# A change to a kernel

A Trainium2 kernel in Tile. Each change is traced through the code before it is run; then its result is given, and at the end why.

## The inputs

From the reference program:

~~~python
D_MODEL = 1024
BATCH = 1
SEQ = 1024
DEPTH = 1
A_HEADS = 4
A_DK = 128
A_DV = 128
A_CHUNK = 64
A_QK_W = A_HEADS * A_DK
A_V_W = A_HEADS * A_DV
B_HEADS = 8
B_KV_GROUPS = 2
B_HPG = B_HEADS // B_KV_GROUPS
B_HEAD_DIM = 64
B_Q_W = B_HEADS * B_HEAD_DIM
B_KV_W = B_KV_GROUPS * B_HEAD_DIM
CMP_LEN = 32
CMP_STRIDE = 16
CMP_HIDDEN = 256
SEL_LEN = 64
SEL_TOPK = 16
WINDOW = 512
Q_BLOCK = 128
FORCE_SCORE = 1e4
NEG = -1e30
ROPE_THETA = 500000.0
ROT_DIM = B_HEAD_DIM // 4
D_FF = 4 * D_MODEL
EPS = 1e-6
IN_SIZES = [A_QK_W, A_QK_W, A_V_W, A_V_W,
            B_Q_W, 6 * B_KV_W, 3 * B_HEADS,
            2 * D_MODEL]
N_IN = int(sum(IN_SIZES))
SPLIT_POINTS = [int(v) for v in np.cumsum(IN_SIZES)[:-1]]
kernel_name = "hgrn2_nsa_gated_hybrid"
_drawn_inputs = setup_inputs
def setup_inputs(seed: int = 0) -> dict:
    key = jax.random.key(seed)
    ks = jax.random.split(key, 20)
    f32 = jnp.float32
    def nrm(k, shape, scale):
        return jax.random.normal(k, shape, f32) * scale
    L = DEPTH
    x = jax.random.normal(ks[0], (BATCH, SEQ, D_MODEL), f32)
    offsets = jax.random.randint(ks[1], (BATCH, 1), 0, 2048, dtype=jnp.int32)
    positions = (offsets + jnp.arange(SEQ, dtype=jnp.int32)[None, :]).astype(jnp.int32)
    return {
        "x": x,
        "positions": positions,
        "norm1_g": 1.0 + nrm(ks[2], (L, D_MODEL), 0.02),
        "w_in": nrm(ks[3], (L, D_MODEL, N_IN), D_MODEL ** -0.5),
        "lb_param": nrm(ks[4], (L + 1, A_QK_W), 0.1),
        "hgrn_norm_g": 1.0 + nrm(ks[5], (L, A_DV), 0.02),
        "cmp_pe_k": nrm(ks[6], (L, CMP_LEN, B_HEAD_DIM), 0.1),
        "cmp_pe_v": nrm(ks[7], (L, CMP_LEN, B_HEAD_DIM), 0.1),
        "cmp_w1_k": nrm(ks[8], (L, CMP_LEN * B_HEAD_DIM, CMP_HIDDEN), (CMP_LEN * B_HEAD_DIM) ** -0.5),
        "cmp_w2_k": nrm(ks[9], (L, CMP_HIDDEN, B_HEAD_DIM), CMP_HIDDEN ** -0.5),
        "cmp_w1_v": nrm(ks[10], (L, CMP_LEN * B_HEAD_DIM, CMP_HIDDEN), (CMP_LEN * B_HEAD_DIM) ** -0.5),
        "cmp_w2_v": nrm(ks[11], (L, CMP_HIDDEN, B_HEAD_DIM), CMP_HIDDEN ** -0.5),
        "w_br_a": nrm(ks[12], (L, A_V_W, D_MODEL), A_V_W ** -0.5),
        "w_br_b": nrm(ks[13], (L, B_Q_W, D_MODEL), B_Q_W ** -0.5),
        "w_out": nrm(ks[14], (L, D_MODEL, D_MODEL), D_MODEL ** -0.5),
        "norm2_g": 1.0 + nrm(ks[15], (L, D_MODEL), 0.02),
        "w_ff1": nrm(ks[16], (L, D_MODEL, D_FF), D_MODEL ** -0.5),
        "w_ff2": nrm(ks[17], (L, D_FF, D_MODEL), D_FF ** -0.5),
        "final_g": 1.0 + nrm(ks[18], (D_MODEL,), 0.02),
    }
def setup_inputs(seed=0):
    import zlib
    import numpy as np
    out = dict(_drawn_inputs(seed))
    spreads = {}
    factors = {'norm1_g': 3.763,
     'hgrn_norm_g': 7.164,
     'cmp_pe_k': 8.0,
     'cmp_pe_v': 23.318,
     'norm2_g': 11.029,
     'final_g': 8.482}
    for name, (base, spread) in spreads.items():
        noise = np.random.default_rng([zlib.crc32(name.encode()), seed]).standard_normal(out[name].shape)
        drawn = base * np.exp(spread * noise) if base else spread * noise
        out[name] = __import__('jax').numpy.asarray(drawn.astype(out[name].dtype))
    for name, factor in factors.items():
        out[name] = (out[name] * factor).astype(out[name].dtype)
    return out
~~~

## The kernel

This version passes the check below. Parts that the changes do not touch are left out, as marked.

~~~python
import math
from contextlib import ExitStack
import concourse.bass as bass
import concourse.tile as tile
from concourse import mybir
from concourse._compat import with_exitstack
from concourse.masks import make_identity
F32 = mybir.dt.float32
F32R = mybir.dt.float32r
BF = mybir.dt.bfloat16
I32 = mybir.dt.int32
AF = mybir.ActivationFunctionType
OP = mybir.AluOpType
AX = mybir.AxisListType
PSUM = bass.MemoryType.PSUM
T = 1024
D = 1024
NT = T // 128
KT = D // 128
FF = 4096
EPS = 1e-6
NEG = -1e30
NH = 8
NC_ = 63
NS4 = 32
CH = 2
LAG = 3
INV_FREQ = [1.0, 0.1939227432012558, 0.03760603070259094, 0.007292664609849453,
            0.0014142135623842478, 0.00027424818836152554, 5.3182957344688475e-05,
            1.0313385246263351e-05]
C_AQ, C_AF, C_AI, C_AG, C_BQ, C_KV, C_BG, C_MG = 0, 512, 1024, 1536, 2048, 2560, 3328, 3352
def split_const(v, bits=12):
    parts = []
    r = v
    for _ in range(3):
        e = math.floor(math.log2(abs(r)))
        s = 2.0 ** (e - bits + 1)
        p = math.floor(r / s) * s
        parts.append(p)
        r -= p
    parts.append(r)
    return parts
def fb(ap):
    return ap.bitcast(F32)
@with_exitstack
def tile_hybrid_block(ctx, tc, x, positions, norm1_g, w_in, lb_param, hgrn_norm_g, pe_k, pe_v,
# ... lines 47 to 49 left out
    consts = ctx.enter_context(tc.tile_pool(name="consts", bufs=1))
    act = ctx.enter_context(tc.tile_pool(name="act", bufs=1))
    sl4 = ctx.enter_context(tc.tile_pool(name="sl4", bufs=1))
    small = ctx.enter_context(tc.tile_pool(name="small", bufs=1))
    ps = ctx.enter_context(tc.tile_pool(name="ps", bufs=1, space=PSUM))
    dram = ctx.enter_context(tc.tile_pool(name="dram", bufs=1, space=bass.MemoryType.DRAM))
    upper = ctx.enter_context(ExitStack())
    attc = upper.enter_context(tc.tile_pool(name="attc", bufs=1))
    x2 = x[0]
    w_in2 = w_in[0]
    def psA(name="psA"):
        return ps.tile([128, 1024], F32, name=name, tag="A", bufs=2)
    def psB(name="psB"):
        return ps.tile([128, 512], F32, name=name, tag="B", bufs=4)
    def s4(dt=F32, name="s4"):
        return sl4.tile([128, 1024], dt, name=name, tag="s4", bufs=NS4)
    def a8(name="a8"):
        return act.tile([128, 4, 512], F32R, name=name, tag="a8", bufs=8)
    bg = []
    clock = [0.0]
    def pump(ns):
        clock[0] += ns
        for e in list(bg):
            while e[1] <= clock[0]:
                try:
                    lag = next(e[0])
                except StopIteration:
                    bg.remove(e)
                    break
                e[1] = clock[0] + lag
    def spawn(gen, delay=0.0):
        e = [gen, clock[0] + delay]
        bg.append(e)
        return e
    def drain(e):
        while e in bg:
            try:
                next(e[0])
            except StopIteration:
                bg.remove(e)
    xtiles = {}
    def load_x(t):
        xt = s4(name="xt")
        nc.sync.dma_start(xt, x2[t * 128:(t + 1) * 128, :])
        xtiles[t] = xt
    def load_row(src):
        g = s4(name="grow")
        nc.sync.dma_start(g, src.broadcast_to([128, D]))
        return g
    class Stream:
        def __init__(self, load, ahead):
            self.specs, self.raw, self.hl = [], {}, {}
            self.i, self.nl, self.nsp, self.stop = 0, 0, 0, 10 ** 9
            self.load, self.ahead, self.k = load, ahead, 0
        def add(self, srcs, shape):
            self.specs.append((srcs if isinstance(srcs, list) else [srcs], shape))
        def ensure(self, nl, nsp):
            last = min(len(self.specs), self.stop)
            while self.nl < min(nl, last):
                srcs, shape = self.specs[self.nl]
                n = shape[0] * shape[1]
                raw = s4(name="wraw")[:, :n].rearrange("p (a b) -> p a b", a=shape[0])
                c = 0
                for src in srcs:
                    w = src.shape[-1]
                    nc.sync.dma_start(raw[:, :, c:c + w], src)
                    c += w
                self.raw[self.nl] = raw
                self.nl += 1
            while self.nsp < min(nsp, self.nl):
                raw = self.raw.pop(self.nsp)
                shape = self.specs[self.nsp][1]
                n = shape[0] * shape[1]
                hi = s4(F32R, name="whi")[:, :n].rearrange("p (a b) -> p a b", a=shape[0])
                lo = s4(F32R, name="wlo")[:, :n].rearrange("p (a b) -> p a b", a=shape[0])
                nc.scalar.copy(hi, raw)
                self.k += 1
                eng = nc.gpsimd if self.k % 3 == 0 else nc.vector
                eng.tensor_tensor(lo, raw, fb(hi), op=OP.subtract)
                self.hl[self.nsp] = (hi, lo)
                self.nsp += 1
        def get(self):
            i = self.i
            self.i += 1
            self.ensure(i + 1 + self.load, i + 1 + self.ahead)
            return self.hl.pop(i)
    W = Stream(4, 2)
    def w_cols(w, c0, n, k0=0, k=KT):
        return w[k0 * 128:(k0 + k) * 128, c0:c0 + n].rearrange("(a p) c -> p a c", p=128)
    vg_w = w_in2[:, C_AI:C_AI + 1024].rearrange("(a p) (i c) -> p a i c", p=128, i=2)
    def add_vg(h):
        for i in range(2):
            W.add([vg_w[:, i * 4:(i + 1) * 4, e, h * 128:(h + 1) * 128] for e in range(2)], (4, 256))
    def add_f(h):
        W.add(w_cols(w_in2, C_AF + h * 128, 128), (KT, 128))
    def add_q(h):
        W.add(w_cols(w_in2, C_AQ + h * 128, 128), (KT, 128))
    def add_mg(ct):
        W.add(w_cols(w_in2, C_MG + ct * 128, 128), (KT, 128))
    def add_t(w, c0, n=512):
        for i in range(4):
            W.add(w_cols(w, c0, n, k0=2 * i, k=2), (2, n))
    add_vg(0)
    add_f(0)
    add_q(0)
    def add_vg2(h):
        for i in range(4):
            W.add([vg_w[:, i * 2:(i + 1) * 2, e, h * 128:(h + 2) * 128] for e in range(2)], (2, 512))
    for h in range(1, 4):
        add_f(h)
        add_q(h)
        if h == 1:
            add_vg(h)
        elif h == 2:
            add_vg2(h)
    for k0, k in ((0, 3), (3, 3), (6, 2)):
        W.add([w_cols(w_in2, C_KV, 256, k0=k0, k=k), w_cols(w_in2, C_BG, 24, k0=k0, k=k)], (k, 280))
    ZSEQ = [("m", 0), ("m", 1)]
    for ct in range(4):
        ZSEQ += [("z", ct), ("m", ct + 2)]
    ZSEQ += [("m", 6), ("m", 7)] + [("z", ct) for ct in range(4, 8)]
    for kind, ct in ZSEQ:
        if kind == "m":
            add_mg(ct)
        elif ct % 2 == 0:
            W.add(w_cols(w_br_a[0], ct * 128, 256, k=4), (4, 256))
    n_q = len(W.specs)
    for th in range(2):
        add_t(w_in2, C_KV + 256)
        add_t(w_in2, C_BQ)
    n_before_merge = len(W.specs)
    for th in range(2):
        for i in range(4):
            W.add(w_cols(w_br_b[0], i * 256, 256, k=4), (4, 256))
        for dh in range(2):
            add_t(w_out[0], dh * 512)
    W.stop = n_q
    nc.scalar.preload_act_table_set("natural_log_exp_and_others")
    grow = s4(name="grow")[:1]
    nc.sync.dma_start(grow, norm1_g)
    load_x(0)
    W.ensure(2, 0)
    for t in range(1, 4):
        load_x(t)
    ident = consts.tile([128, 128], F32)
    make_identity(nc, ident)
    mhalf = consts.tile([128, 8], F32)
    nc.vector.memset(mhalf, -0.5)
    ones = consts.tile([1, 128], F32)
    nc.vector.memset(ones, 1.0)
    pgb = psA("pgb")
    for i in range(2):
        nc.tensor.matmul(pgb[:, i * 512:(i + 1) * 512], ones, grow[:, i * 512:(i + 1) * 512], start=True, stop=True)
    def mm3(o, l, r, start, stop):
        nc.tensor.matmul(o, l[0], r[0], start=start, stop=False)
        nc.tensor.matmul(o, l[0], r[1], start=False, stop=False)
        nc.tensor.matmul(o, l[1], r[0], start=False, stop=stop)
    def rms_scale(src, scr, n):
        st = small.tile([128, 2], F32, name="st", tag="st", bufs=6)
        nc.scalar.activation(scr, src, AF.Square, accum_out=st[:, 0:1])
        nc.gpsimd.tensor_scalar(st[:, 0:1], st[:, 0:1], 1.0 / n, EPS, op0=OP.mult, op1=OP.add)
        nc.gpsimd.tensor_tensor(st[:, 1:2], st[:, 0:1], mhalf[:, 0:1], op=OP.pow)
        return st[:, 1:2]
    def transposed(src, t, dst):
        sl = slice((t % 4) * 128, (t % 4 + 1) * 128)
        for q in range(2):
            pt = psB("pt")
            for j in range(4):
                kt = q * 4 + j
                nc.tensor.transpose(pt[:, j * 128:(j + 1) * 128], src[:, kt * 128:(kt + 1) * 128], ident)
            p3 = pt.rearrange("p (a c) -> p a c", a=4)
            hi, lo = dst[q]
            nc.scalar.copy(hi[:, :, sl], p3)
            nc.vector.tensor_tensor(lo[:, :, sl], p3, fb(hi[:, :, sl]), op=OP.subtract)
    XT = [[(a8("xh"), a8("xl")) for _ in range(2)] for _ in range(2)]
    def X_mov(kt, th):
        hi, lo = XT[th][kt // 4]
        return hi[:, kt % 4, :], lo[:, kt % 4, :]
    def X_st(kt, t):
        sl = slice((t % 4) * 128, (t % 4 + 1) * 128)
        hi, lo = XT[t // 4][kt // 4]
        return hi[:, kt % 4, sl], lo[:, kt % 4, sl]
    def gemm_T(w, o=None):
        o = o or psA("gT")
        for th in range(2):
            for kt in range(KT):
                mm3(o[:, th * 512:(th + 1) * 512], (w[0][:, kt, :], w[1][:, kt, :]), X_mov(kt, th),
                    kt == 0, kt == KT - 1)
                if kt % 4 == 3:
                    pump(2600)
        return o
    def sigmoid(dst, src, tmp):
        nc.scalar.activation(tmp, src, AF.Exp, scale=-1.0)
        nc.scalar.activation(tmp, tmp, AF.Ln, bias=1.0)
        nc.scalar.activation(dst, tmp, AF.Exp, scale=-1.0)
    Q, SG, VG = {}, {}, {}
    yaT = {}
    XN = {}
    def norm1(t):
        xt = xtiles.pop(t)
        XN[t] = s4(name="xn")
        rs = rms_scale(xt, XN[t], D)
        nc.vector.scalar_tensor_tensor(XN[t], xt, rs, pgb, op0=OP.mult, op1=OP.mult)
# ... lines 253 to 275 left out
    def proj_vg(h, prologue=False):
        if prologue:
            norm1(0)
            W.ahead = 0
        wvg = [W.get(), W.get()]
        if prologue:
            transposed(XN.pop(0), 0, XT[0])
            norm1(1)
            W.ahead = 2
        for tp in range(4):
            vg_pair(h, tp, wvg, prologue)
    def proj_vg2(h):
        wvg = [W.get() for _ in range(4)]
        for t in range(NT):
            pv = psB("pv")
# ... lines 291 to 307 left out
    def proj_f(h):
        pf = gemm_T(W.get())
        SG[h] = s4(name="sg")
        sigmoid(SG[h], pf, SG[h])
    def proj_q(h):
        pq = gemm_T(W.get())
        Q[h] = s4(name="qT")
        nc.scalar.copy(Q[h], pq)
    proj_vg(0, prologue=True)
    hng = attc.tile([128, 128], F32)
# ... lines 318 to 324 left out
    posi = attc.tile([8, 128], I32)
    nc.sync.dma_start(posi, positions[0].rearrange("(a p) -> a p", p=128))
    posf = attc.tile([8, 128], F32)
    nc.vector.tensor_copy(posf, posi)
    cols = attc.tile([128, 72], F32)
# ... lines 330 to 339 left out
    MAGIC = 1.5 * 2.0 ** 23
    trig = attc.tile([128, 2, 8, 8], F32)
# ... lines 342 to 370 left out
    lbc = attc.tile([128, 4], F32)
    nc.vector.tensor_tensor(lbc, lbe[:, 0], lbs, op=OP.mult)
    omc = attc.tile([128, 4], F32)
    nc.vector.tensor_scalar(omc, lbc, -1.0, 1.0, op0=OP.mult, op1=OP.add)
    nomc = attc.tile([128, 4], F32)
    nc.vector.tensor_scalar(nomc, omc, -1.0, None, op0=OP.mult)
    identb = attc.tile([128, 128], BF)
# ... lines 378 to 380 left out
    diag = attc.tile([128, 128], BF)
# ... lines 382 to 384 left out
    far = attc.tile([128, 128], BF)
# ... lines 386 to 388 left out
    cmask = attc.tile([128, 8, 64], BF)
    cvalid = attc.tile([128, 64], F32)
# ... lines 391 to 398 left out
    evod = attc.tile([128, 2, 128], F32R)
# ... lines 400 to 403 left out
    scan0 = attc.tile([128, 512], F32)
    nc.gpsimd.memset(scan0, 1.0)
    nc.gpsimd.memset(scan0.rearrange("p (a c) -> p a c", a=8)[:, :, 0:1], 0.0)
    def hgrn(h):
        S = None
        st = []
        for q4 in range(2):
# ... lines 411 to 419 left out
            cc = small.tile([128, 3, 4], F32, name="cc", tag="cc", bufs=2)
# ... lines 421 to 424 left out
            ec = small.tile([128, 3, 4], F32, name="ec", tag="ec", bufs=2)
# ... lines 426 to 430 left out
            nc.vector.tensor_tensor(kd, kd, ep, op=OP.mult)
            sigmoid(gs, vg[:, 1], gs)
            nc.gpsimd.tensor_tensor(gs, gs, vg[:, 1], op=OP.mult)
            nc.gpsimd.tensor_tensor(gs, gs, hng[:, None, :].to_broadcast([128, 4, 128]), op=OP.mult)
# ... lines 435 to 456 left out
            for j in range(4):
# ... lines 458 to 461 left out
                if n < 7:
                    S2 = sc[:, 512 + j * 128:640 + j * 128]
                    if n:
                        nc.vector.tensor_scalar(S2, S, ec[:, 2, j:j + 1], None, op0=OP.mult)
                        nc.vector.scalar_tensor_tensor(S2, pkv[:, sl], ec[:, 1, j:j + 1], S2,
                                                       op0=OP.mult, op1=OP.add)
                    else:
                        nc.vector.tensor_scalar(S2, pkv[:, sl], ec[:, 1, j:j + 1], None, op0=OP.mult)
                    S = S2
            yield 4000.0
# ... lines 472 to 478 left out
            ss = small.tile([128, 2, 4], F32, name="ss", tag="ss", bufs=2)
# ... lines 480 to 500 left out
    proj_q(0)
    hg = [spawn(hgrn(0))]
    def next_head(h):
        if len(hg) > 1:
            drain(hg.pop(0))
        hg.append(spawn(hgrn(h)))
    proj_f(1)
    proj_q(1)
# ... lines 509 to 512 left out
    for _ in proj_vg2(2):
# ... lines 514 to 517 left out
    ma_d = dram.tile([D, T], F32, name="ma_d")
    gb_d = dram.tile([D, T], F32, name="gb_d")
    cos, sin = trig[:, 0], trig[:, 1]
    gat = attc.tile([128, NT, 24], F32)
    kcS = attc.tile([128, 2, 64], F32)
    vcS = attc.tile([64, 2, 2, 64], F32R)
    wkc = [W.get() for _ in range(3)]
    kct = [s4(name="kct").rearrange("p (t c) -> p t c", t=4) for _ in range(2)]
    for t in range(NT):
# ... lines 527 to 532 left out
        nc.scalar.activation(gat[:, t], p[:, 256:280], AF.Exp, scale=-1.0)
    del wkc
    nc.vector.tensor_scalar(gat, gat, 1.0, None, op0=OP.add)
    nc.vector.reciprocal(gat, gat)
# ... lines 537 to 549 left out
    C = Stream(2, 1)
# ... lines 551 to 553 left out
    def compress():
# ... lines 555 to 559 left out
        for kv in range(2):
# ... lines 561 to 581 left out
            for i in range(5):
                if i < 4:
                    fh = s4(F32R, name="fh").rearrange("p (j x c) -> p j x c", j=4, x=2)
                    for j in range(4):
                        p_ = i * 4 + j
                        for g in range(2):
# ... lines 588 to 590 left out
                            nc.vector.scalar_tensor_tensor(fh[:, j, 1, gs_], src, pec[kv][:, p_:p_ + 1],
                                                           fb(fh[:, j, 0, gs_]), op0=OP.add, op1=OP.subtract)
                    fhs.append(fh)
                if i:
                    w = C.get()
                    fh = fhs[i - 1]
                    for j in range(4):
# ... lines 598 to 611 left out
            w2t = ct_[:, 768:1024].rearrange("p (i e d) -> p i e d", i=2, e=2)
            for e in range(2):
                nc.sync.dma_start(w2t[:, :, e, :], w2d[0].rearrange("(a p) d -> p a d", p=128))
            yield 5200.0
            pg = psB("pgl")
            for i in range(2):
                nc.tensor.transpose(pg[:, i * 126:(i + 1) * 126], hx[:, i * 128:(i + 1) * 128], ident[:126, :126])
            hT = ct_[:, 512:764].rearrange("p (i g c) -> p i g c", i=2, g=2)
            nc.vector.tensor_copy(ct_[:, 512:764], pg[:, :252])
            yield 2600.0
            pc2 = psB("pc2")
            if kv == 0:
                for i in range(2):
                    nc.tensor.matmul(pc2[:, :126], w2t[:, i].rearrange("p e d -> p (e d)"),
                                     hT[:, i].rearrange("p g c -> p (g c)"), start=i == 0, stop=i == 1)
                nc.vector.memset(kcS[:, :, 63:64], 0.0)
                nc.scalar.copy(kcS[:, :, :63], pc2[:, :126].rearrange("p (g c) -> p g c", g=2))
            else:
                for g in range(2):
                    for i in range(2):
                        nc.tensor.matmul(pc2[:63, g * 64:(g + 1) * 64], hT[:, i, g, :], w2t[:, i, 0, :],
                                         start=i == 0, stop=i == 1)
                pv_ = pc2[:63, :128].rearrange("p (g c) -> p g c", g=2)
                nc.scalar.copy(vcS[:63, :, 0, :], pv_)
                nc.vector.tensor_tensor(vcS[:63, :, 1, :], pv_, fb(vcS[:63, :, 0, :]), op=OP.subtract)
            yield 500.0
    XF = {"A11": XT[0][0], "A12": XT[0][1], "A22": XT[1][1], "S3": XT[1][0]}
    xs_d = dram.tile([2, 128, 4, 512], F32, name="xs_d")
    def both(nm, i):
        if nm in ("S1", "S2", "S4"):
            if nm not in XF:
                XF[nm] = tuple([s4(F32R, name="xf").rearrange("p (a c) -> p a c", a=2) for _ in range(2)]
                               for _ in range(2))
            return [x_[i] for x_ in XF[nm]]
        return [x_[:, 2 * i:2 * i + 2, :] for x_ in XF[nm]]
    def split_f(nm, i, v):
        h, l = both(nm, i)
        nc.scalar.copy(h, v)
        nc.vector.tensor_tensor(l, v, fb(h), op=OP.subtract)
    def ftile():
        return s4(name="ft").rearrange("p (a c) -> p a c", a=2)
    def factors():
        for i in range(2):
            (h11, l11), (h12, l12), (h21, l21), (h22, l22) = [[fb(x_) for x_ in both(nm, i)]
                                                              for nm in ("A11", "A12", "S3", "A22")]
            s1, s2 = ftile(), ftile()
            nc.gpsimd.tensor_tensor(s1, h21, h22, op=OP.add)
            nc.gpsimd.tensor_tensor(s2, l21, l22, op=OP.add)
            yield 4000.0
            nc.vector.tensor_tensor(s1, s1, s2, op=OP.add)
            split_f("S1", i, s1)
            yield 2600.0
            nc.vector.tensor_tensor(s2, s1, h11, op=OP.subtract)
            nc.vector.tensor_tensor(s2, s2, l11, op=OP.subtract)
            split_f("S2", i, s2)
            yield 4000.0
            nc.vector.tensor_tensor(s1, h12, s2, op=OP.subtract)
            nc.vector.tensor_tensor(s1, s1, l12, op=OP.add)
            split_f("S4", i, s1)
            yield 4000.0
    def factor3():
        for x_ in range(2):
            nc.sync.dma_start(xs_d[x_], fb(XF["S3"][x_]))
        yield 2600.0
        for i in range(2):
            (h11, l11), (h21, l21) = [[fb(x_) for x_ in both(nm, i)] for nm in ("A11", "S3")]
            s1, s2 = ftile(), ftile()
            nc.gpsimd.tensor_tensor(s1, h11, h21, op=OP.subtract)
            nc.vector.tensor_tensor(s2, l11, l21, op=OP.subtract)
            nc.vector.tensor_tensor(s1, s1, s2, op=OP.add)
            split_f("S3", i, s1)
            yield 4000.0
    GPAIRS = 4
    G_ORDER = ("P1", "P6", "P7", "P2", "P5", "P4", "P3")
    G_X = {"P1": "A11", "P2": "A12", "P3": "S4", "P4": "A22", "P5": "S1", "P6": "S2", "P7": "S3"}
    G_W = {"P1": "B11", "P2": "B21", "P3": "B22", "P4": "T4", "P5": "T1", "P6": "T2", "P7": "T3"}
    GWR, GWS, G_OP, G_PS, G_T, G_G = {}, {}, {}, {}, {}, {}
    def gate_load(p):
        GWR[p] = []
        for q in range(2):
            r = s4(name="gwr").rearrange("p (a c) -> p a c", a=4)
            nc.sync.dma_start(r, w_cols(w_in2, C_MG + 1024 + p * 256, 256, k0=4 * q, k=4))
            GWR[p].append(r)
        GWS[p] = {"B11": GWR[p][0][:, :, :128], "B21": GWR[p][1][:, :, :128], "B22": GWR[p][1][:, :, 128:]}
    def gate_sums(p):
        b11, b21, b22 = [GWS[p][x_] for x_ in ("B11", "B21", "B22")]
        b12 = GWR[p][0][:, :, 128:]
        ta, tb = [s4(name="gwt").rearrange("p (x a c) -> p x a c", x=2, a=4) for _ in range(2)]
        sub = lambda o, x_, y_: nc.gpsimd.tensor_tensor(o, x_, y_, op=OP.subtract)
        sub(ta[:, 0], b12, b11)
        sub(ta[:, 1], b22, ta[:, 0])
        sub(tb[:, 0], b22, b12)
        sub(tb[:, 1], b21, ta[:, 1])
        GWS[p].update(T1=ta[:, 0], T2=ta[:, 1], T3=tb[:, 0], T4=tb[:, 1])
    def gate_prep(p, nm):
        if nm == G_ORDER[3] and p + 1 < GPAIRS:
            gate_sums(p + 1)
        op = s4(F32R, name="gwo")
        h, l = [op[:, x_ * 512:(x_ + 1) * 512].rearrange("p (a c) -> p a c", a=4) for x_ in range(2)]
        nc.scalar.copy(h, GWS[p][G_W[nm]])
        nc.vector.tensor_tensor(l, GWS[p][G_W[nm]], fb(h), op=OP.subtract)
        G_OP[p, nm] = (h, l)
        if nm == G_ORDER[-1]:
            del GWS[p], GWR[p]
            if p + 2 < GPAIRS:
                gate_load(p + 2)
    def gate_prod(p, nm):
        if nm == "P1":
            G_PS[p] = {"a": psB("ga")}
        elif nm == "P6":
            pa = psA("gc")
            G_PS[p].update(c=pa[:, :512], e=pa[:, 512:])
        elif nm == "P7":
            G_PS[p]["d"] = psB("gd")
        ps_ = G_PS[p]
        dst = ps_[{"P1": "a", "P2": "a", "P6": "c", "P7": "d", "P4": "d", "P5": "e", "P3": "e"}[nm]]
        first = nm in ("P1", "P6", "P7", "P5")
        h, l = G_OP.pop((p, nm))
        for kt in range(4):
            xh, xl = [x_[:, kt % 2, :] for x_ in both(G_X[nm], kt // 2)]
            for i, (w_, x_) in enumerate(((h, xh), (h, xl), (l, xh))):
                nc.tensor.matmul(dst, w_[:, kt, :], x_, start=first and kt == 0 and i == 0,
                                 stop=kt == 3 and i == 2, skip_group_check=True)
            if kt == 1:
                pump(1300)
        pump(1300)
        add = lambda o, a, b: nc.vector.tensor_tensor(o, a, b, op=OP.add)
        neg = lambda o, a: nc.scalar.activation(o, a, AF.Exp, scale=-1.0)
        def gate_out(ct, g):
            nc.scalar.activation(g, g, AF.Ln, bias=1.0)
            nc.scalar.activation(g, g, AF.Exp, scale=-1.0)
            nc.sync.dma_start(gb_d[ct * 128:(ct + 1) * 128, :], g)
        if nm == "P1":
            G_T[p] = [s4(name="gp"), s4(name="gu")]
            nc.scalar.copy(G_T[p][0][:, :512], ps_["a"])
        elif nm == "P6":
            add(G_T[p][0][:, 512:], ps_["c"], G_T[p][0][:, :512])
        elif nm == "P7":
            add(G_T[p][1][:, :512], ps_["d"], G_T[p][0][:, 512:])
        elif nm == "P2":
            G_G[p] = [s4(name="gb") for _ in range(2)]
            neg(G_G[p][0][:, :512], ps_["a"])
        elif nm == "P5":
            g = G_G[p][1][:, 512:]
            add(g, ps_["e"], G_T[p][1][:, :512])
            neg(g, g)
        elif nm == "P4":
            g = G_G[p][0][:, 512:]
            add(g, ps_["d"], G_T[p][0][:, 512:])
            neg(g, g)
            gate_out(2 * p, G_G[p][0])
        else:
            g = G_G[p][1][:, :512]
            add(g, ps_["e"], G_T[p][0][:, 512:])
            neg(g, g)
            gate_out(2 * p + 1, G_G[p][1])
            del G_G[p], G_T[p], G_PS[p]
    GA = {}
    for kind, ct in ZSEQ:
        if kind == "m":
            pg = gemm_T(W.get())
            GA[ct] = s4(name="ga")
            sigmoid(GA[ct], pg, GA[ct])
            if ct == 0:
                cmp_ = spawn(compress())
                W.load, W.ahead = 2, 1
            elif ct == 1:
                for e in hg:
                    drain(e)
            elif ct == 5:
                drain(cmp_)
                fac = spawn(factors())
            elif ct == 7:
                drain(fac)
                spawn(factor3())
            continue
        if ct % 2 == 0:
            wa = W.get()
        if ct == 6:
            gate_load(0)
        pz = psA("pz")
        cs = slice((ct % 2) * 128, (ct % 2) * 128 + 128)
        for th in range(2):
            ts_ = slice(th * 512, (th + 1) * 512)
            for kt in range(4):
                mm3(pz[:, ts_], (wa[0][:, kt, cs], wa[1][:, kt, cs]),
                    (yaT[kt][0][:, ts_], yaT[kt][1][:, ts_]), kt == 0, kt == 3)
            pump(2600)
        nc.vector.tensor_tensor(GA[ct], GA[ct], pz, op=OP.mult)
        nc.sync.dma_start(ma_d[ct * 128:(ct + 1) * 128, :], GA.pop(ct))
    for e in list(bg):
        drain(e)
    yaT.clear()
    wa = None
    g_seq = [(p, nm) for p in range(GPAIRS) for nm in G_ORDER]
    n_gp = 0
    for s, (p, nm) in enumerate(g_seq):
        if s == 0:
            gate_sums(0)
            gate_load(1)
        while n_gp < min(len(g_seq), s + 4):
            gate_prep(*g_seq[n_gp])
            n_gp += 1
        if s == len(g_seq) - 7:
            W.stop = n_before_merge
            W.load, W.ahead = 5, 4
            W.ensure(W.i + 4, W.i)
        elif s == len(g_seq) - 3:
            W.ensure(W.i + 4, W.i + 2)
        gate_prod(p, nm)
    for nm in ("S1", "S2", "S4"):
        del XF[nm]
    for x_ in range(2):
        nc.sync.dma_start(fb(XF["S3"][x_]), xs_d[x_])
    KV, QT = {}, {}
    qS, kS, vS = {}, {}, {}
    def proj_b(th):
        for dst, n in ((KV, "kvt"), (QT, "qt")):
            ws = [W.get() for _ in range(4)]
            dst[th] = [s4(name=n).rearrange("p (t c) -> p t c", t=2) for _ in range(2)]
            for j in range(4):
                p = psB("pp")
                for kt in range(KT):
                    w = ws[kt // 2]
                    mm3(p, X_st(kt, th * 4 + j), (w[0][:, kt % 2, :], w[1][:, kt % 2, :]), kt == 0, kt == KT - 1)
                    if kt % 2 and kt < 7:
                        pump(1300)
                nc.scalar.copy(dst[th][j // 2][:, j % 2, :], p)
                pump(1300)
            del ws
            if dst is KV:
                kvp = spawn(prep_kv(th))
        drain(kvp)
    def rope2(v, th, i, n, tmp, eng=None):
        eng = eng or nc.vector
        t0 = th * 4 + i * 2
        c = cos[:, t0:t0 + 2, None, :].to_broadcast([128, 2, n, 8])
        s = sin[:, t0:t0 + 2, None, :].to_broadcast([128, 2, n, 8])
        a, b = v[:, :, :, 0:8], v[:, :, :, 8:16]
        m = 2 * n * 8
        ta = tmp[:, :m].rearrange("p (t n f) -> p t n f", t=2, n=n)
        tb = tmp[:, m:2 * m].rearrange("p (t n f) -> p t n f", t=2, n=n)
# ... lines 854 to 859 left out
    KXS = {}
    def prep_kv(th):
# ... lines 862 to 876 left out
        for br in range(2):
            for g in range(2):
# ... lines 879 to 888 left out
                yield 1300.0
        del KV[th]
    def prep(th):
        qt = QT[th]
# ... lines 893 to 898 left out
        QX = {}
        def split_q(h2):
            qx = QX[h2] = s4(F32R, name="qx").rearrange("p (h t x d) -> p h t x d", h=2, t=4, x=2)
            for i in range(2):
                src = qt[i].rearrange("p t (h d) -> p h t d", h=NH)[:, h2:h2 + 2]
                hi = qx[:, :, 2 * i:2 * i + 2, 0, :]
                nc.scalar.copy(hi, src)
                nc.vector.tensor_tensor(qx[:, :, 2 * i:2 * i + 2, 1, :], src, fb(hi), op=OP.subtract)
# ... lines 907 to 922 left out
        for h2 in range(0, NH, 2):
# ... lines 924 to 937 left out
            yield 800.0
        del QT[th]
    proj_b(0)
    W.load, W.ahead = 4, 3
    yb = {}
    PC = {}
    PP = {}
    def scores(qb, g):
# ... lines 946 to 948 left out
        if g == 0:
# ... lines 950 to 954 left out
            cst = small.tile([128, 3, 8], F32, name="cst", tag="cst", bufs=2)
            pcm3 = pcm.rearrange("p (h c) -> p h c", h=NH)
            nc.vector.tensor_reduce(cst[:, 0], pcm3, axis=AX.X, op=OP.max, negate=True)
            Pc = pcp.tile([128, 512], F32, name="Pc", tag="h2", bufs=2).rearrange("p (h c) -> p h c", h=NH)
# ... lines 959 to 969 left out
        den = small.tile([128, 3, 8], F32, name="den", tag="den", bufs=3)
        pair = 2 if qb < 4 else 1
        for br, kb0 in ((0, 0), (1, k_lo)):
            nk = (qb + 1 - kb0) * 128
            for h0 in range(0, 4, pair):
                sc = psA("sc")
                for hh in range(h0, h0 + pair):
                    off = (hh - h0) * 512
                    for half in range(2):
# ... lines 979 to 985 left out
                        for x_ in range(2):
                            nc.tensor.matmul(sc[:, cs], qS[th][g][:, hh, qsl], kS[half][br][:, g * 2 + x_, ks],
                                             start=x_ == 0, stop=x_ == 1 and not masks)
                        for mi, (k, m) in enumerate(masks):
                            nc.tensor.matmul(sc[:, off + k * 128:off + (k + 1) * 128], identb, m, start=False,
# ... lines 991 to 1015 left out
    def t_step(qb, g, br, k):
# ... lines 1017 to 1028 left out
        nc.vector.tensor_tensor(pth[:n, 1], pt[:n], fb(pth[:n, 0]), op=OP.subtract)
        return pth
    def finish(qb, g, oT):
        th, qj = qb // 4, qb % 4
# ... lines 1033 to 1038 left out
        yield
        if (th, 0) not in yb:
            for g_ in range(2):
                yb[th, g_] = (s4(F32R, name="ybh").rearrange("p (a c) -> p a c", a=2),
                              s4(F32R, name="ybl").rearrange("p (a c) -> p a c", a=2))
        py = psB("py")
# ... lines 1045 to 1052 left out
    pcp = upper.enter_context(tc.tile_pool(name="pcp", bufs=1))
# ... lines 1054 to 1059 left out
    def merge(th, lag):
# ... lines 1061 to 1063 left out
        for ct in range(KT):
            if ct % 2 == 0:
                wb = W.get()
            cs = slice((ct % 2) * 128, (ct % 2) * 128 + 128)
            while len(gms) < min(KT, ct + 2):
                gm = s4(name="gm").rearrange("p (x c) -> p x c", x=2)
                cn = len(gms)
                nc.sync.dma_start(gm[:, 0], ma_d[cn * 128:(cn + 1) * 128, ts_])
                nc.sync.dma_start(gm[:, 1], gb_d[cn * 128:(cn + 1) * 128, ts_])
                gms.append(gm)
            gm = gms[ct]
            gms[ct] = None
# ... lines 1076 to 1087 left out
    def attend():
        for _ in scores(0, 0):
# ... lines 1090 to 1092 left out
        for si in range(len(steps) + LAG):
            if si < len(steps):
                qb, g, br, k, i, n = steps[si]
                u = units.index((qb, g))
                if i == 0 and si:
                    for _ in nxt:
                        yield 1300.0
                    if u + 1 < len(units):
                        if units[u + 1] == (4, 0):
                            drain(pr)
                        if units[u + 1] == (7, 1):
                            W.stop = 10 ** 9
# ... lines 1105 to 1107 left out
                    else:
                        nxt = iter(())
                        W.stop, W.load, W.ahead = 10 ** 9, 1, 1
                        zb[0] = spawn(merge(0, 2600.0), 5200.0)
                pths[si] = t_step(qb, g, br, k)
                want = -(-(i + 1) * n_all // n)
# ... lines 1114 to 1118 left out
            if j >= 0:
# ... lines 1120 to 1130 left out
                for x_ in range(2):
                    nc.tensor.matmul(oT, vv, pth[:m, x_], start=i == 0 and x_ == 0, stop=i == n - 1 and x_ == 1)
                for f in list(fin):
                    if next(f, 0) == 0:
                        fin.remove(f)
                if i == n - 1:
                    f = finish(qb, g, oTs.pop((qb, g)))
                    next(f)
                    fin.append(f)
            yield 1300.0
        for f in fin:
# ... lines 1142 to 1144 left out
    def first():
        yield from prep(0)
        yield from at
    at_ = first()
    bg_at = spawn(at_)
    proj_b(1)
    bg.remove(bg_at)
    pr = spawn(prep(1), 2000.0)
    for ns in at_:
        pump(ns)
    PP = PC = None
    W.load, W.ahead = 4, 3
    upper.close()
    mlp = ctx.enter_context(tc.tile_pool(name="mlp", bufs=1, reuse_waits="tile"))
    h_d = dram.tile([T, D], F32, name="h_d")
    XO, HN, HS1 = {}, {}, []
    class Two:
        def __init__(self, name):
            self.t = [s4(F32R, name=name).rearrange("p (a c) -> p a c", a=2) for _ in range(2)]
        def kt(self, k):
            return self.t[k // 2][:, k % 2, :]
    class One:
        def __init__(self, name):
            self.t = a8(name)
        def kt(self, k):
            return self.t[:, k, :]
    def turned(nm, srcs, i):
        if nm not in XO:
            kind = Two if nm in ("S2", "S3", "S4") else One
            XO[nm] = (kind("xoh"), kind("xol"))
        pt = psB("pt")
# ... lines 1176 to 1186 left out
    def norm2(th, hs_):
        for j in range(5):
# ... lines 1189 to 1204 left out
            if i % 2 == 0:
                HS1.append(s4(name="hs1"))
            hm = HN[4 + i]
            a11, a12, a21, a22 = HN[i][:, :512], HN[i][:, 512:], hm[:, :512], hm[:, 512:]
            s1 = HS1[i // 2][:, (i % 2) * 512:(i % 2) * 512 + 512]
            nc.vector.tensor_tensor(s1, a21, a22, op=OP.add)
            nc.vector.tensor_tensor(a21, a11, a21, op=OP.subtract)
            nc.vector.tensor_tensor(a11, s1, a11, op=OP.subtract)
            nc.gpsimd.tensor_tensor(a12, a12, a11, op=OP.subtract)
    def drain_gen(g):
        for _ in g:
            pass
    def turn(nm, banks):
        x0, c0 = {"S1": (None, 0), "S2": (0, 0), "S3": (4, 0), "S4": (0, 512), "A22": (4, 512)}[nm]
        srcs = [HS1[j // 2][:, (j % 2) * 512:(j % 2) * 512 + 512] if x0 is None else HN[x0 + j][:, c0:c0 + 512]
                for j in range(4)]
        for i in banks:
            turned(nm, srcs, i)
    NP = FF // 256
    FORDER = ("P1", "P6", "P7", "P2", "P5", "P4", "P3")
    FX = {"P1": "A11", "P2": "A12", "P3": "S4", "P4": "A22", "P5": "S1", "P6": "S2", "P7": "S3"}
    FW = {"P1": "B11", "P2": "B21", "P3": "B22", "P4": "T4", "P5": "T1", "P6": "T2", "P7": "T3"}
    W1R, W1S, FOP, PB = {}, {}, {}, {}
    u_d = [dram.tile([7, 128, 512], F32, name="u_d") for _ in range(NP)]
    RING = {}
    def ring(key, n, i, dt=F32):
        r = RING.setdefault(key, {})
        if i % n not in r:
            r[i % n] = s4(dt, name=key)
        return r[i % n]
    def f1_load(p):
        W1R[p] = []
        for q in range(2):
            r = ring("w1r", 4, 2 * p + q).rearrange("p (a c) -> p a c", a=4)
            nc.sync.dma_start(r, w_cols(w_ff1[0], p * 256, 256, k0=4 * q, k=4))
            W1R[p].append(r)
        W1S[p] = {"B11": W1R[p][0][:, :, :128], "B21": W1R[p][1][:, :, :128], "B22": W1R[p][1][:, :, 128:]}
    def f1_sums(p):
        b11, b21, b22 = [W1S[p][x_] for x_ in ("B11", "B21", "B22")]
        b12 = W1R[p][0][:, :, 128:]
        ta, tb = [ring("w1t", 4, 2 * p + q).rearrange("p (x a c) -> p x a c", x=2, a=4) for q in range(2)]
        sub = lambda o, x_, y_: nc.gpsimd.tensor_tensor(o, x_, y_, op=OP.subtract)
        sub(ta[:, 0], b12, b11)
        sub(ta[:, 1], b22, ta[:, 0])
        sub(tb[:, 0], b22, b12)
        sub(tb[:, 1], b21, ta[:, 1])
        W1S[p].update(T1=ta[:, 0], T2=ta[:, 1], T3=tb[:, 0], T4=tb[:, 1])
    def split2(src, op, shape):
        h, l = [op[:, x_ * 512:(x_ + 1) * 512].rearrange("p (a c) -> p a c", a=shape) for x_ in range(2)]
        nc.scalar.copy(h, src)
        nc.vector.tensor_tensor(l, src, fb(h), op=OP.subtract)
        return h, l
    n_op = [0]
    def f1_prep(p, nm, i=None):
        if nm == FORDER[4 if p < 2 else 3] and p < NP - 1:
            f1_sums(p + 1)
        FOP[p, nm] = split2(W1S[p][FW[nm]], ring("w1op", 5, n_op[0] if i is None else i, F32R), 4)
        n_op[0] += 1
        if nm == FORDER[-1]:
            del W1S[p], W1R[p]
            if p + 2 < NP:
                f1_load(p + 2)
    UP = {}
    def f1_prod(p, nm):
        if nm == "P1":
            PB[p] = {"a": psB("f1a")}
        elif nm == "P6":
            pa = psA("f1c")
            PB[p].update(c=pa[:, :512], e=pa[:, 512:])
        elif nm == "P7":
            PB[p]["d"] = psB("f1d")
        bank = {"P1": "a", "P2": "a", "P6": "c", "P7": "d", "P4": "d", "P5": "e", "P3": "e"}[nm]
# ... lines 1277 to 1285 left out
        add = lambda o, a, b: nc.vector.tensor_tensor(o, a, b, op=OP.add)
        def sq(o, eng):
            nc.scalar.activation(o, o, AF.Relu)
            eng.tensor_tensor(o, o, o, op=OP.mult)
        if nm == "P1":
            post["p1"] = mlp.tile([128, 512], F32, name="p1", tag="p1", bufs=2)
            nc.scalar.copy(post["p1"], ps_["a"])
        elif nm == "P6":
            post["u2"] = mlp.tile([128, 512], F32, name="u2", tag="u2", bufs=2)
            add(post["u2"], ps_["c"], post["p1"])
        elif nm == "P7":
            post["u3"] = mlp.tile([128, 512], F32, name="u3", tag="u3", bufs=2)
            add(post["u3"], ps_["d"], post["u2"])
        elif nm == "P2":
            ua = post["ua"] = ring("ua", 2, p).rearrange("p (x c) -> p x c", x=2)
            nc.scalar.activation(ua[:, 0], ps_["a"], AF.Relu)
            nc.gpsimd.tensor_tensor(ua[:, 0], ua[:, 0], ua[:, 0], op=OP.mult)
        elif nm == "P5":
            ua = post["ua"]
            ud = post["ud"] = ring("ud", 1, 0)[:, (p % 2) * 512:(p % 2) * 512 + 512]
# ... lines 1306 to 1309 left out
            nc.sync.dma_start(u_d[p][0:2].rearrange("x p c -> p x c"), ua)
        elif nm == "P4":
            ud = post["ud"]
            ub = post["ub"] = ring("ub", 2, p).rearrange("p (x c) -> p x c", x=2)
# ... lines 1314 to 1318 left out
        else:
# ... lines 1320 to 1324 left out
            nc.sync.dma_start(u_d[p][4:6].rearrange("x p c -> p x c"), uc)
            del UP[p], PB[p]
    GORDER = (
        (3, ((0, 0), None, 0), ((1, 0, 1), (1, 1, -1))),
# ... lines 1329 to 1335 left out
    LAST = 6
    ACC = {}
    GR, GOP, GB, GW = {}, {}, {}, {}
    fg = []
    def g_load(i, p):
        slot, (b1, b2, sg), _ = GORDER[i]
        t0 = s4(name="gr").rearrange("p (x c) -> p x c", x=2)
        nc.sync.dma_start(t0[:, 0], u_d[p][slot])
        def blk(b):
            r0 = (2 * p + b[0]) * 128
            return w_ff2[0][r0:r0 + 128, b[1] * 512:(b[1] + 1) * 512]
        if b2 is None:
            nc.sync.dma_start(t0[:, 1], blk(b1))
            GR[i, p] = (t0, None)
        else:
            n = (i * NP + p) % 8
            if n // 2 not in GW:
                GW[n // 2] = act.tile([128, 4, 512], F32, name="gw", tag="a8", bufs=8)
# ... lines 1354 to 1357 left out
    def g_prep(i, p):
        t0, t1 = GR.pop((i, p))
        if t1 is not None:
            nc.gpsimd.tensor_tensor(t0[:, 1], t1[:, 0], t1[:, 1], op=OP.add if GORDER[i][1][2] > 0 else OP.subtract)
        GOP[i, p] = (split2(t0[:, 0:1], s4(F32R, name="gu"), 1), split2(t0[:, 1:2], s4(F32R, name="gx"), 1))
    def g_mm(i, p, js):
        (uh, ul), (wh, wl) = GOP[i, p]
        for j in js:
            sl = slice(j * 128, (j + 1) * 128)
            mm3(GB[i][j], (uh[:, 0, sl], ul[:, 0, sl]), (wh[:, 0], wl[:, 0]), p == 0, p == NP - 1)
    def g_post(i, j):
        for th, dh, sg in GORDER[i][2]:
            a = ACC[th * 4 + j][:, dh * 512:(dh + 1) * 512]
            nc.vector.tensor_tensor(a, a, GB[i][j], op=OP.add if sg > 0 else OP.subtract)
    def g_banks(i):
        pa = psA("gA")
        GB[i] = [pa[:, :512], pa[:, 512:], psB("gB"), psB("gB")]
    FS = {}
    def finish_h(t):
        o = s4(name="o")
        st = small.tile([128, 3], F32, name="stf", tag="stf", bufs=4)
        nc.scalar.activation(o[:, :512], ACC[t][:, :512], AF.Square, accum_out=st[:, 0:1])
        nc.gpsimd.tensor_scalar(st[:, 0:1], st[:, 0:1], 1.0 / D, EPS, op0=OP.mult, op1=OP.add)
        nc.gpsimd.tensor_tensor(ACC[t][:, :512], ACC[t][:, :512], fg[0][:, :512], op=OP.mult)
        FS[t] = (o, st)
    def finish_t(t):
        if t in FS:
# ... lines 1385 to 1392 left out
            nc.sync.dma_start(out[0, t * 128:(t + 1) * 128, 512:], o[:, 512:])
            return
        o = s4(name="o")
        rs = rms_scale(ACC[t], o, D)
        nc.vector.scalar_tensor_tensor(o, ACC[t], rs, fg[0], op0=OP.mult, op1=OP.mult)
        nc.sync.dma_start(out[0, t * 128:(t + 1) * 128, :], o)
    seq = [("f", 0, "P1"), ("f", 1, "P1"), ("f", 0, "P2"), ("f", 1, "P2")]
    seq += [("f", p, nm) for p in range(NP) for nm in FORDER if p > 1 or nm not in ("P1", "P2")]
    n_f = len(seq)
    seq += [("g", i, p) for i in range(7) for p in range(NP)]
    AHEAD, LOADS = 4, 7
    n_prep, n_load = [0], [n_f]
    def ahead(s):
        while n_load[0] < min(len(seq), s + LOADS + 1):
            g_load(*seq[n_load[0]][1:])
            n_load[0] += 1
        while n_prep[0] < min(len(seq), s + AHEAD + 1):
            k, a, b = seq[n_prep[0]]
            (f1_prep if k == "f" else g_prep)(a, b)
            n_prep[0] += 1
    g2b = load_row(norm2_g)
    for th in range(2):
        if th == 0:
            drain(zb.pop(0))
        else:
            for _ in merge(1, 0.0):
                pump(1300)
        hs_ = []
        for j in range(4):
            t = th * 4 + j
            hx = s4(name="hx")
            nc.sync.dma_start(hx, x2[t * 128:(t + 1) * 128, :])
            hs_.append(hx)
        for dh in range(2):
            ws = [W.get() for _ in range(4)]
            if th == 1 and dh == 0:
                drain(n2)
                f1_load(0)
                f1_sums(0)
# ... lines 1432 to 1436 left out
            def w_out_mm(p, j, kts):
                sl = slice(j * 128, (j + 1) * 128)
                for kt in kts:
                    w = ws[kt // 2]
                    mh, ml = M[th][kt // 4][0][:, kt % 4, sl], M[th][kt // 4][1][:, kt % 4, sl]
                    mm3(p, (mh, ml), (w[0][:, kt % 2, :], w[1][:, kt % 2, :]), kt == 0, kt == KT - 1)
                    if kt == 3:
                        pump(2600)
            early = []
            if th == 1 and dh == 0:
                for j in range(2):
                    early.append(psB("po"))
                    w_out_mm(early[j], j, range(6))
            for j in range(4):
# ... lines 1451 to 1464 left out
                pump(2600)
            del ws
        del M[th]
        if th == 0:
            n2 = spawn(norm2(0, hs_))
        else:
            drain_gen(n21)
# ... lines 1472 to 1474 left out
    TURNS = {0: (("S2", (0, 2)),), 1: (("S3", (0, 2)),), 2: (("S2", (1, 3)), ("S3", (1, 3))),
             3: (("S1", range(4)),), 4: (("A22", range(4)),), 5: (("S4", range(4)),)}
    for s, (k, a, b) in enumerate(seq):
        ahead(s)
        if k == "f":
            f1_prod(a, b)
            for nm, banks in TURNS.get(s, ()):
                turn(nm, banks)
            continue
# ... lines 1484 to 1489 left out
        if p == NP // 2 and i == 0:
                fg.append(load_row(final_g.rearrange("(o d) -> o d", o=1)))
                for t in range(NT):
                    if t % 2 == 0:
                        at8 = act.tile([128, 4, 512], F32, name="acc", tag="a8", bufs=8)
# ... lines 1495 to 1513 left out
_INS = ['x', 'positions', 'norm1_g', 'w_in', 'lb_param', 'hgrn_norm_g', 'cmp_pe_k', 'cmp_pe_v', 'cmp_w1_k',
        'cmp_w2_k', 'cmp_w1_v', 'cmp_w2_v', 'w_br_a', 'w_br_b', 'w_out', 'norm2_g', 'w_ff1', 'w_ff2', 'final_g']
def kernel(**inputs):
# ... lines 1517 to 1521 left out
    for name in _INS:
        a = np.ascontiguousarray(inputs[name])
        arrays[f"in_{name}_dram"] = a
        args.append(nc.dram_tensor(f"in_{name}_dram", a.shape, mybir.dt.from_np(a.dtype), kind="ExternalInput").ap())
    args.append(nc.dram_tensor("out_0_dram", (1, T, D), F32, kind="ExternalOutput").ap())
# ... lines 1527 to 1531 left out
~~~

## The check

Each version is built for the chip and then run in the instruction-level simulator with its race detector on. The run must end, and the outputs must be finite and agree with the reference within bounds. A version can fail by a data race, a semaphore race, a deadlock, NaN or inf, wrong values, a read of memory that it has not written, or a refusal by the build. The simulator fills memory that was never written with NaN and refuses most reads of bytes that still belong to an earlier tile. Tile gives a tile its slot at its first write; tiles of one tag take their slots in the order in which the code first writes them, while other ready work may be reordered; a deadlock over slots is found when the kernel is built.

## Change 1, to the kernel above

~~~diff
--- before.py
+++ after.py
@@ -164,15 +164,19 @@
             add_vg2(h)
     for k0, k in ((0, 3), (3, 3), (6, 2)):
         W.add([w_cols(w_in2, C_KV, 256, k0=k0, k=k), w_cols(w_in2, C_BG, 24, k0=k0, k=k)], (k, 280))
-    ZSEQ = [("m", 0), ("m", 1)]
-    for ct in range(4):
-        ZSEQ += [("z", ct), ("m", ct + 2)]
-    ZSEQ += [("m", 6), ("m", 7)] + [("z", ct) for ct in range(4, 8)]
+    ZSEQ = []
+    for ct in range(8):
+        ZSEQ.append(("m", ct))
+        if ct >= 2:
+            ZSEQ.append(("z", ct - 2))
+    ZSEQ += [("z", 6), ("z", 7)]
     for kind, ct in ZSEQ:
         if kind == "m":
             add_mg(ct)
         elif ct % 2 == 0:
             W.add(w_cols(w_br_a[0], ct * 128, 256, k=4), (4, 256))
+    for ct in range(2):
+        add_mg(8 + ct)
     n_q = len(W.specs)
     for th in range(2):
         add_t(w_in2, C_KV + 256)
@@ -644,12 +648,13 @@
                                for _ in range(2))
             return [x_[i] for x_ in XF[nm]]
         return [x_[:, 2 * i:2 * i + 2, :] for x_ in XF[nm]]
-    def split_f(nm, i, v):
+    def ftile():
+        return s4(name="ft").rearrange("p (a c) -> p a c", a=2)
+    def split_s(nm, i, v):
         h, l = both(nm, i)
         nc.scalar.copy(h, v)
+        yield 1300.0
         nc.vector.tensor_tensor(l, v, fb(h), op=OP.subtract)
-    def ftile():
-        return s4(name="ft").rearrange("p (a c) -> p a c", a=2)
     def factors():
         for i in range(2):
             (h11, l11), (h12, l12), (h21, l21), (h22, l22) = [[fb(x_) for x_ in both(nm, i)]
@@ -657,18 +662,20 @@
             s1, s2 = ftile(), ftile()
             nc.gpsimd.tensor_tensor(s1, h21, h22, op=OP.add)
             nc.gpsimd.tensor_tensor(s2, l21, l22, op=OP.add)
-            yield 4000.0
+            yield 5200.0
             nc.vector.tensor_tensor(s1, s1, s2, op=OP.add)
-            split_f("S1", i, s1)
-            yield 2600.0
+            yield 1300.0
+            yield from split_s("S1", i, s1)
             nc.vector.tensor_tensor(s2, s1, h11, op=OP.subtract)
             nc.vector.tensor_tensor(s2, s2, l11, op=OP.subtract)
-            split_f("S2", i, s2)
-            yield 4000.0
-            nc.vector.tensor_tensor(s1, h12, s2, op=OP.subtract)
-            nc.vector.tensor_tensor(s1, s1, l12, op=OP.add)
-            split_f("S4", i, s1)
-            yield 4000.0
+            yield 2600.0
+            yield from split_s("S2", i, s2)
+            nc.gpsimd.tensor_tensor(s1, h12, l12, op=OP.add)
+            yield 2600.0
+            nc.vector.tensor_tensor(s1, s1, s2, op=OP.subtract)
+            yield 1300.0
+            yield from split_s("S4", i, s1)
+            yield 1300.0
     def factor3():
         for x_ in range(2):
             nc.sync.dma_start(xs_d[x_], fb(XF["S3"][x_]))
@@ -678,9 +685,14 @@
             s1, s2 = ftile(), ftile()
             nc.gpsimd.tensor_tensor(s1, h11, h21, op=OP.subtract)
             nc.vector.tensor_tensor(s2, l11, l21, op=OP.subtract)
+            yield 2600.0
             nc.vector.tensor_tensor(s1, s1, s2, op=OP.add)
-            split_f("S3", i, s1)
-            yield 4000.0
+            yield 1300.0
+            yield from split_s("S3", i, s1)
+            yield 1300.0
+    def all_factors():
+        yield from factors()
+        yield from factor3()
     GPAIRS = 4
     G_ORDER = ("P1", "P6", "P7", "P2", "P5", "P4", "P3")
     G_X = {"P1": "A11", "P2": "A12", "P3": "S4", "P4": "A22", "P5": "S1", "P6": "S2", "P7": "S3"}
@@ -775,20 +787,15 @@
             if ct == 0:
                 cmp_ = spawn(compress())
                 W.load, W.ahead = 2, 1
-            elif ct == 1:
+            elif ct == 2:
                 for e in hg:
                     drain(e)
-            elif ct == 5:
+            elif ct == 7:
                 drain(cmp_)
-                fac = spawn(factors())
-            elif ct == 7:
-                drain(fac)
-                spawn(factor3())
+                spawn(all_factors())
             continue
         if ct % 2 == 0:
             wa = W.get()
-        if ct == 6:
-            gate_load(0)
         pz = psA("pz")
         cs = slice((ct % 2) * 128, (ct % 2) * 128 + 128)
         for th in range(2):
@@ -799,16 +806,20 @@
             pump(2600)
         nc.vector.tensor_tensor(GA[ct], GA[ct], pz, op=OP.mult)
         nc.sync.dma_start(ma_d[ct * 128:(ct + 1) * 128, :], GA.pop(ct))
-    for e in list(bg):
-        drain(e)
     yaT.clear()
     wa = None
-    g_seq = [(p, nm) for p in range(GPAIRS) for nm in G_ORDER]
+    for ct in range(2):
+        if ct == 1:
+            gate_load(1)
+        pg = gemm_T(W.get())
+        gb = s4(name="gb")
+        sigmoid(gb, pg, gb)
+        nc.sync.dma_start(gb_d[ct * 128:(ct + 1) * 128, :], gb)
+    g_seq = [(p, nm) for p in range(1, GPAIRS) for nm in G_ORDER]
+    gate_sums(1)
+    gate_load(2)
     n_gp = 0
     for s, (p, nm) in enumerate(g_seq):
-        if s == 0:
-            gate_sums(0)
-            gate_load(1)
         while n_gp < min(len(g_seq), s + 4):
             gate_prep(*g_seq[n_gp])
             n_gp += 1
@@ -819,6 +830,8 @@
         elif s == len(g_seq) - 3:
             W.ensure(W.i + 4, W.i + 2)
         gate_prod(p, nm)
+    for e in list(bg):
+        drain(e)
     for nm in ("S1", "S2", "S4"):
         del XF[nm]
     for x_ in range(2):
~~~

### Trace

1. Hunks in order.
- H1: `ZSEQ` becomes m0 m1 m2 z0 m3 z1 … m7 z5 z6 z7; two specs `add_mg(8)`, `add_mg(9)` are added before `n_q`. Touches stream `W`, tag `s4`.
- H2: `split_f` becomes the generator `split_s` with a yield between the hi copy and the lo subtract. Touches `XF`.
- H3: `factors` gets new lags; S4 is formed as `h12 + l12` on GpSimd, then minus `s2`.
- H4: `factor3` gets more yields; `all_factors` chains both generators.
- H5: `hg` is drained at m2, `cmp_` at m7; `all_factors` is spawned at m7; `gate_load(0)` is removed.
- H6: the `bg` drain leaves its place; gate columns 0 and 1 come from `gemm_T` (PSUM tag A, `XT`, `gb_d`); `g_seq` runs over pairs 1 to 3.
- H7: the `bg` drain now stands after the `g_seq` loop.

2. Stream order. The spec loop and the use loop both walk `ZSEQ` and both take the z weight on `ct % 2 == 0`. The two new specs follow z6's spec and are taken by the two new `W.get()` calls. `n_q` is counted after them, so `W.stop` admits them. Columns are `C_MG + 8*128 = 4376` and 4504, the same as `C_MG + 1024 + 0*256` of the old pair 0. They go to rows 0 to 255 of `gb_d`, as `gate_out(0)` and `gate_out(1)` did. Specs and gets agree.

3. `yaT` and `GA`. z0 follows m2, where `for e in hg: drain(e)` runs, so `yaT` is filled before z0. Each z(ct) follows m(ct), so `GA[ct]` exists. `sigmoid(gb, pg, gb)` reads PSUM on ScalarE for its first activation and then works in place in SBUF, which is legal.

4. Gate bookkeeping. `gate_load(1)` runs at ct 1, then `gate_sums(1)`, `gate_load(2)`. `gate_prep(1,"P2")` calls `gate_sums(2)`, with `GWS[2]` set. `gate_prep(1,"P3")` loads pair 3 (1+2 < 4) at s=3. `gate_prep(2,"P2")` is index 10, run at s=7, and calls `gate_sums(3)` after that load. `len(g_seq)` is 21, so the `W` lines fire at s=14 and s=18. No key is missing.

5. Algebra and operands in `factors`. S4 = (h12 + l12) − s2 equals the old h12 − s2 + l12 up to rounding. The new GpSimd add has SBUF operands only. It overwrites `s1` after the lo subtract of S1 and the first S2 subtract have read it in program order, and Tile tracks that write-after-read.

6. The suspicion. The removed drain made all factor writes precede the gate products. Tile takes dependencies from program order, and program order now depends on `pump`. Two questions follow. Is S3 overwritten before the new `gemm_T` reads `XT[1][0]`? Are S1, S2, S3, S4 written before `gate_prod` reads them?

7. Pump rule. After `next`, `e[1] = clock[0] + lag`, and every lag in `factors` and `factor3` is positive, so one `pump` call advances `all_factors` by at most one segment. The spawn at m7 sets `e[1]` to the current clock C.

8. Segments of `factors`, per i, by the lag that ends each:
- a: GpSimd sums, 5200
- b: add, 1300
- c: S1 hi, 1300
- d: S1 lo and two subtracts, 2600
- e: S2 hi, 1300
- f: S2 lo and GpSimd add, 2600
- g: subtract, 1300
- h: S4 hi, 1300
- k: S4 lo, 1300

`factor3` then runs: DMAs to `xs_d` (2600), and per i: subtracts (2600), add (1300), hi (1300), lo (1300).

9. Pumps of 2600 after the spawn. z5, z6 and z7 give 2 each. Each `gemm_T` pumps at `kt % 4 == 3`, 2 per th, 4 per call, 8 for both. The total is 14.
- Pump 1 (C+2600): a0, next due at C+7800. Pump 2: nothing.
- Pump 3 (C+7800): b0. Pumps 4 to 10: c0, d0, e0, f0, g0, h0, k0.
- Pump 11 (C+28600): a1, due at C+33800. Pump 12: nothing.
- Pump 13 (C+33800): b1. Pump 14 (C+36400): c1, S1 hi for i=1.

`factor3` has not begun, so both `gemm_T` calls read `XT[1][0]` unchanged. The first question closes at pump 14.

10. `gate_prod` pumps 1300 after kt 1 and 1300 after kt 3. `gate_prep` does not pump. The order is P1, P6, P7, P2, P5, P4, P3, and kt 0,1 read `both(.., 0)`, kt 2,3 read `both(.., 1)`.
- P1 reads A11, intact. Mid pump: d1 (due C+37700, met exactly), S1 lo, next due at C+40300. End pump (C+39000): nothing.
- P6 reads S2. kt 0,1 read the i=0 tiles, written at e0 and f0. Mid pump (C+40300): e1 runs `h, l = both("S2", 1)`, `nc.scalar.copy(h, v)`, `yield 1300.0`. Only hi is written.
- kt 2 then issues `(h, xh), (h, xl), (l, xh)` with `xl` from `XF["S2"][1][1]`. Its writer `nc.vector.tensor_tensor(l, v, fb(h), op=OP.subtract)` is segment f1, which runs at P6's end pump (C+41600), after the matmuls of kt 2 and 3.

11. What that tile is. `both` creates `s4(F32R, name="xf")` four times at the first call for "S2" (segment e0), one tile for each of hi/lo and i. The lo tile for i=1 has no writer before f1. So the matmul `(h, xl)` at P6, kt 2, reads a tile that was never written and that has had no first write to give it a slot. No wait can order it after f1, because f1 is traced later.

12. Check of the count. Another live generator in `bg` would not move the clock, since only `pump` does. `W.get`, `sigmoid` and `gate_sums` hold no pump. The equalities at C+37700 and C+40300 are exact sums of whole numbers. If e1 were late, hi would be unwritten too, and f1 would need one more pump than the printed lines give.

13. Later places.
- P7 reads S3. The state at its start is f1 done, due C+44200. Its pumps reach C+42900 and C+44200 (g1). `factor3` has not started, so P7 of pair 1 multiplies raw A21 from `XT[1][0]` in place of A11 − A21. This gives finite wrong values in gate columns 2 and 3.
- P2's pumps run h1 and k1, so S4 is complete before P3. S1 is complete before P5.
- P5's mid pump saves `XT[1][0]` to `xs_d` before any overwrite. `factor3` needs about 12 further pumps and ends near P2 of pair 2; its last hi and lo writes fall around P7 of pair 2, which may also see a partial S3.
- The restore DMA follows the final drain.

14. Slots. `compress` now lives until m7, while fewer `GA` tiles are live late (about 3 in place of 4). The `s4` total against 32 cannot be formed, as `compress` and `hgrn` are partly left out.

15. Weighing. The read of the unwritten S2 lo tile at P6 of pair 1 is fixed by trace order and holds on every schedule. It comes before the wrong S3 at P7. A slot deadlock is possible but not shown. The fault could be reported as a build refusal or as NaN, but its nature is a read of memory never written, and that is the forecast.

Verdict before the run: it reads memory that it has not written, or goes out of bounds (chance of passing: 2 in 100).

### Result

The version read memory that it had not written, or went out of bounds.

~~~text
RuntimeError: Attempt to read data for sbuf tensor xf_3547 (id: 308) accessed memory that's potentially conflicting with
  - ga_3431 (line 65, id: 295)
~~~

## Trying a fix

Steps 10 and 11 found this: `xf_3547` (id 308) fits S2's lo tile for i=1, read unwritten at P6 over bytes of `ga_3431` (id 295, allocated at line 65, `s4`). Step 13's raw S3 shares the cause. Draining `bg` after both `gemm_T` calls, before the products, mends both.

~~~diff
--- before.py
+++ after.py
@@ -816,4 +816,6 @@
         sigmoid(gb, pg, gb)
         nc.sync.dma_start(gb_d[ct * 128:(ct + 1) * 128, :], gb)
+    for e in list(bg):
+        drain(e)
     g_seq = [(p, nm) for p in range(1, GPAIRS) for nm in G_ORDER]
     gate_sums(1)
@@ -831,6 +833,4 @@
             W.ensure(W.i + 4, W.i + 2)
         gate_prod(p, nm)
-    for e in list(bg):
-        drain(e)
     for nm in ("S1", "S2", "S4"):
         del XF[nm]
~~~

All of `factors` and `factor3` is now traced after the two `gemm_T` reads of raw A21 and before P1, so every S2, S4 and S3 read follows its write, and `xs_d` holds A21 for the restore. Slots are the risk: twelve `xf` tiles, four of `ft` and two of pair 1 meet there, about 18 of 32, and the later gate load matches the old kernel. Left-out lines, likely harmless, leave some doubt. Chance of passing: 88 in 100.

The patched version passed the check.

The pass confirms that finishing `factors` and `factor3` before P1 cures the refused read; no run tested raw S3 alone, nor was the patched version run on a chip. It gives up spreading the segments from d1 on over the gate products. The forecast's "All of `factors` and `factor3` is now traced after the two `gemm_T` reads" is false: step 9 puts a0 to c1 within the z steps and those calls.

## Why change 1 failed

Tile orders a read only after writes that are already traced, and here `pump` decides what is traced. Before the change, `drain(fac)` at `ct == 7` finished the writes of S1, S2 and S4, and the `bg` drain finished `factor3` before any `gate_prod`; the change removed the first and moved the second. On a chip the matmul would take stale SBUF bytes, and P7 would use A21 for A11 − A21 (not run).

The trace in hindsight. Step 10 decided it, on the pump count of step 9: 6 + 8 = 14 pumps, c1 at C+36400, d1 at C+37700, e1 at C+40300, f1 at C+41600, after P6's kt 2 and 3. Step 6 is loose: it credits the `bg` drain alone, although `drain(fac)` had finished the S1, S2 and S4 writes. Step 14's open `s4` total is settled for both versions: each was built and ran, so neither deadlocked over slots. Step 15's doubt is settled too: the report was a refused read, neither a build refusal nor NaN. Step 13's raw S3 at P7 was not reported, since that run stopped earlier; in the patched version `factor3` ends before P1.

To carry over. When a `drain` of a spawned generator is removed or moved behind the code that reads its tiles, count the `pump` calls against the generator's yields and check that each tile's write, hi and lo apart, is traced before the first read that needs it. For a tile rewritten in place, as `XT[1][0]` is for S3, check also that the rewrite is traced after the last read of the old contents.
